# A change to a kernel

A Trainium2 kernel in raw Bass. Each change is traced through the code before it is run; then its result is given, and at the end why.

## The inputs

From the reference program:

~~~python
D_MODEL = 1024
BATCH = 1
SEQ = 512
DEPTH = 2
GRID_W = 64
CTX_LEN = 256
HEAD_DIM = 64
D_MIX = D_MODEL
A_HEADS = D_MIX // (2 * HEAD_DIM)
A_DIM = A_HEADS * HEAD_DIM
B_Q_HEADS = D_MIX // (2 * HEAD_DIM)
B_KV_HEADS = max(1, B_Q_HEADS // 4)
B_Q_DIM = B_Q_HEADS * HEAD_DIM
B_KV_DIM = B_KV_HEADS * HEAD_DIM
C_HEADS = D_MIX // HEAD_DIM
C_DIM = C_HEADS * HEAD_DIM
EVEN_SPLITS = (3 * A_DIM, A_DIM, A_HEADS, A_HEADS, A_HEADS, A_HEADS, B_Q_DIM, B_KV_DIM, B_KV_DIM)
IN_EVEN = sum(EVEN_SPLITS)
IN_ODD = 3 * C_DIM
SHORT_CONV = 3
DELTA_CHUNK = 64
Q_BLOCK = 128
NA_ROWS_MAX = 8
NA_COLS = 16
ROPE_THETA = 10000.0
N_EXPERTS = 16
EXPERT_FF = D_MODEL
EC_CAPACITY = 2
N_EVEN = (DEPTH + 1) // 2
N_ODD = DEPTH // 2
EPS = 1e-6
F32 = jnp.float32
kernel_name = 'hybrid_deltanet_gqa_natten_ecmoe_dit'
~~~

The reference program's inputs, by name, type and shape:

~~~text
x: float32 [1, 512, 1024]
c: float32 [1, 1024]
ctx: float32 [1, 256, 1024]
c_ctx: float32 [1024]
ada_w: float32 [2, 1024, 6144]
ada_b: float32 [2, 6144]
ln1_g: float32 [2, 1024]
ln2_g: float32 [2, 1024]
even_w_in: float32 [1, 1024, 2848]
even_conv_w: float32 [1, 3, 1536]
even_a_log: float32 [1, 2, 8]
even_dt_bias: float32 [1, 2, 8]
even_out_norm_g: float32 [1, 64]
even_q_norm_g: float32 [1, 64]
even_k_norm_g: float32 [1, 64]
even_w_out: float32 [1, 1024, 1024]
odd_w_in: float32 [1, 1024, 3072]
odd_rpb: float32 [1, 16, 15, 31]
odd_w_out: float32 [1, 1024, 1024]
router_w: float32 [2, 1024, 16]
expert_w_gate: float32 [2, 16, 1024, 1024]
expert_w_up: float32 [2, 16, 1024, 1024]
expert_w_down: float32 [2, 16, 1024, 1024]
final_norm_g: float32 [1024]
~~~

## The kernel

This version passes the check below. Parts that the changes do not touch are left out, as marked.

~~~python
from contextlib import ExitStack
import numpy as np
import concourse.bass as bass
from concourse import mybir
from concourse.alu_op_type import AluOpType as ALU
ACT = mybir.ActivationFunctionType
AX = mybir.AxisListType.X
F32 = mybir.dt.float32
P = 128
D = 1024
KT = D // P
CTX, LAT = 256, 512
TOK = CTX + LAT
CT, LT = CTX // P, LAT // P
NT = CT + LT
HD = 64
# ... lines 17 to 25 left out
AK = 2 * AH * HD
CONV_TILES = 3 * AH * HD // P
# ... lines 28 to 56 left out
        first = np.clip(qc - 8, 0, 48)
# ... lines 58 to 97 left out
    def __init__(self, eng, sem):
        self.eng, self.sem, self.count = eng, sem, 0
# ... lines 100 to 109 left out
def bc(ap, shape):
    return ap.broadcast_to(shape)
def build(nc, t, out):
    ctx = ExitStack()
    with ctx:
        def sb(name, words):
            return ctx.enter_context(nc.sbuf_tensor(name + "_sb", [P, words], F32))
        def sem(name):
            return ctx.enter_context(nc.semaphore(name))
        ps = ctx.enter_context(nc.psum_tensor("ps", [P, 8, 512], F32))
        hs = sb("h", NT * D)
        H = hs[:, :].rearrange("p (t d) -> p t d", t=NT)
        ring_t = sb("ring", RING * D)
        ring = ring_t[:, :].rearrange("p (u n) -> p u n", u=RING)
        base_t = sb("base", 321)
        IDENT, ONES, SLOT, PIDX = base_t[:, 0:P], base_t[:, P:2 * P], base_t[:, 256:320], base_t[:, 320:321]
# ... lines 126 to 141 left out
        def region(first, words, pattern=None, **kw):
            assert first + words <= WORK, (first, words, WORK)
            ap = work[:, first:first + words]
            return ap.rearrange(pattern, **kw) if pattern else ap
        gb_rows = nc.dram_tensor("gb_rows", [32, TOK], F32, kind="Internal").ap()
# ... lines 147 to 149 left out
        attn_rows = nc.dram_tensor("attn_rows", [2 * NT, P, AH * P], F32, kind="Internal").ap()
# ... lines 151 to 307 left out
        GB = region(15040, NT * 32, "p (t d w h) -> p t d w h", t=NT, d=2, w=2)
# ... lines 309 to 311 left out
        EG, EK, EGL, GLAST = small(3), small(4), small(5), small(6)
# ... lines 313 to 328 left out
        YC = H
# ... lines 330 to 402 left out
        def v4(ap):
            return ap.rearrange("p (t d h) -> p t d h", t=NT, d=2)
# ... lines 405 to 613 left out
        XS = region(16200, 2 * XW, "p (b n) -> p b n", b=2)
        CV = region(16200 + 2 * XW, 2 * XW, "p (b n) -> p b n", b=2)
        CC = region(7168, 3 * TOK, "p (b n) -> p b n", b=3)
        QKVT = region(20900, NT * 3 * 512, "p (t n) -> p t n", t=NT)
        cv_zero, cv_x, cv_c, cv_s, cv_tr, cv_outd, cv_outa, cv_xc = (sem(n) for n in (
            "cv_zero", "cv_x", "cv_c", "cv_s", "cv_tr", "cv_outd", "cv_outa", "cv_step"))
        def conv_pe(pe):
            def back(c):
# ... lines 622 to 626 left out
                for tt in range(NT):
                    bank, col = (b, (tt - CT) * P) if tt >= CT else (b + 1, tt * P)
                    tr = pe.transpose(ps[:, bank, col:col + P], CC[:, c % 3, tt * P:(tt + 1) * P], IDENT)
# ... lines 630 to 667 left out
        def conv_dve(dve):
# ... lines 669 to 671 left out
            for g in (0, 1 + CTX, XW - 1):
                last = nc.vector.memset(XS[:, :, g:g + 1], 0.0)
            last.then_inc(cv_zero, 1)
            for c in range(CONV_TILES + 2):
                if c < CONV_TILES:
                    dve.wait_ge(cv_x, c + 1)
                    if c >= 2:
                        dve.wait_ge(cv_s, c - 1)
                    y, x, n = CV[:, c % 2, 0:XW - 2], XS[:, c % 2, :], XW - 2
                    step(nc.vector.tensor_scalar(y, x[:, 0:n], CW[:, c, 0:1], None, ALU.mult))
                    step(nc.vector.scalar_tensor_tensor(y, x[:, 1:n + 1], CW[:, c, 1:2], y, ALU.mult, ALU.add))
                    nc.vector.scalar_tensor_tensor(y, x[:, 2:n + 2], CW[:, c, 2:3], y, ALU.mult, ALU.add).then_inc(cv_c, 1)
                if c >= 2:
                    m = c - 2
# ... lines 686 to 718 stand in the diff
        GT_, V32_, G64_, VAB_ = range(4)
        def lp(stage, g, t_, d=1):
# ... lines 721 to 742 stand in the diff
            act.wait_ge(cv_outa, CONV_TILES)
# ... lines 744 to 758 stand in the diff
            step(nc.vector.tensor_scalar(r[:, :, 0, :], r[:, :, 0, :], HD ** -0.5, None, ALU.mult))
            nc.vector.memset(S.rearrange("p d q n -> p (d q n)"), 0.0)
            for tt in range(NT):
                x = QKVT[:, tt, 0:AK].rearrange("p (h d) -> p h d", d=HD)
                nc.vector.tensor_tensor(x, x, bc(DSS[:, 2, tt * 16:tt * 16 + 16].unsqueeze(2), [P, 16, HD]),
                                        ALU.mult).then_inc(dn_qk, 1)
            return step
        def qtr(tt):
            return QKVT[:, tt, 0:512].rearrange("p (q n) -> p q n", q=4)
# ... lines 768 to 800 stand in the diff
                    for h in range(8):
# ... lines 802 to 808 stand in the diff
                n = 2 * g + t_
                pe.wait_ge(dn_la, lv(GT_, g, t_))
                pe.wait_ge(dn_ld, lv(GT_, g, t_))
                for d in range(2):
# ... lines 813 to 822 left out
                mm.then_inc(dn_lp, 1)
            for t_ in range(2):
                n = 2 * g + t_
                pe.wait_ge(dn_la, lv(V32_, g, t_))
                pe.wait_ge(dn_ld, lv(V32_, g, t_))
                pe.wait_ge(dn_wd, g + 1)
                pe.wait_ge(dn_v, 3 * g + 3)
# ... lines 830 to 837 stand in the diff
                n = 2 * g + t_
                for d in range(2):
# ... lines 840 to 851 stand in the diff
            tt, d = ORDER[i]
            if i >= 2:
                pe.wait_ge(dn_cd, cd("s", i - 2))
                pe.wait_ge(dn_ok, i - 1)
            for q in range(4):
                mm = pe.matmul(ps[:, i % 2, q * P:(q + 1) * P], KTR[:, tt, q, :], S[:, d, q, :], start=True, stop=True)
            mm.then_inc(dn_cp, 1)
            for q in range(4):
# ... lines 860 to 867 stand in the diff
                pe.wait_ge(dn_cd, cd("rr", i))
                if i >= 1:
                    pe.wait_ge(dn_cd, cd("vn", i - 1))
                for h in range(8):
                    mm = pe.matmul(ps[:, 4, h * HD:(h + 1) * HD], WX[:, w_slot(tt, d), h, :], RR[:, h, :],
                                   start=True, stop=True)
                mm.then_inc(dn_cp, 1)
                if i + 1 < hi:
                    chunk_first_pe(pe, i + 1)
                pe.wait_ge(dn_cd, cd("vn", i))
                pe.wait_ge(dn_ktl, i + 1)
                if i >= 1:
                    pe.wait_ge(dn_cd, cd("s", i - 1))
                for q in range(4):
                    mm = pe.matmul(ps[:, 5, q * P:(q + 1) * P],
                                   KTL[:, i % 2, 2 * q:2 * q + 2, :].rearrange("p h n -> p (h n)"),
                                   VN[:, 2 * q:2 * q + 2, :].rearrange("p h n -> p (h n)"), start=True, stop=True)
# ... lines 885 to 1004 stand in the diff
            tt, d = ORDER[i]
            v = QKVT[:, tt, AK:AK + 512].rearrange("p (h n) -> p h n", h=8)
            dve.wait_ge(dn_cp, cp("ks", i))
            step(nc.vector.tensor_tensor(RR, ps[:, i % 2, :].rearrange("p (h n) -> p h n", h=8), col(v4(EG)[:, tt, d, :]),
                                         ALU.mult))
            last = nc.vector.tensor_tensor(RR, v, RR, ALU.subtract)
            if d == 1:
# ... lines 1012 to 1110 stand in the diff
            sp.dma_start(AMASK, t["masks"].rearrange("p (d n) -> p d n", d=2)).then_inc(dn_masks, 16)
# ... lines 1112 to 1142 stand in the diff
        og_sq, og_ss, og_rt, og_ok, yt_tr, yt_ok, yt_oka, h_back, op_mm, op_ok, op_x = (sem(n) for n in (
            "og_sq", "og_ss", "og_rt", "og_ok", "yt_tr", "yt_ok", "yt_oka", "h_back", "op_mm", "op_ok", "op_x"))
        OJ = region(6400, 1024, "p (b n) -> p b n", b=2)
        OSS = region(7424, 3 * 48, "p (w n) -> p w n", w=3)
        YT = region(0, KT * TOK, "p (k t) -> p k t", k=KT)
        PROD = region(16200, 4 * 512, "p (b n) -> p b n", b=4)
        def gated_act(act):
            for tt in range(NT):
                if tt == 0:
                    act.wait_ge(dn_ok, len(ORDER))
                if tt >= 2:
                    act.wait_ge(og_ss, tt - 1)
                nc.scalar.activation(OJ[:, tt % 2, :], YC[:, tt, 0:512], ACT.Square).then_inc(og_sq, 1)
# ... lines 1156 to 1170 left out
        def yt_pe(pe):
            pe.wait_ge(og_ok, NT)
            for k in range(KT):
# ... lines 1174 to 1176 left out
                for tt in range(NT):
                    bank, col = (2 * (k % 2) + 1, tt * P) if tt < CT else (2 * (k % 2), (tt - CT) * P)
                    tr = pe.transpose(ps[:, bank, col:col + P], YC[:, tt, k * P:(k + 1) * P], IDENT)
# ... lines 1180 to 1223 left out
        XP = region(6144, 1024, "p (k s) -> p k s", k=KT)
        XSC = region(7168, 512, "p (k s) -> p k s", k=KT)
        HID, HIDC = region(7680, D), region(8704, 512)
# ... lines 1227 to 1231 left out
        LG, AFF = (region(28800 + 96 * i, 96, "p (t e) -> p t e", t=NT) for i in range(2))
        MX = region(29088, 24, "p (w t) -> p w t", w=4)
        XG, XGC = region(13312, D), region(14336, D)
# ... lines 1235 to 1238 left out
        PICKF = region(29768, 2 * CAP_L)
        PICKU = region(29896, CAP_L).bitcast(mybir.dt.uint32)
        TOKL, TOKC = (region(29960 + 8 * i, 8).bitcast(mybir.dt.uint32) for i in range(2))
        WSL, WSC = region(29976, 8), region(29984, 8)
        TOKH, TOKX = (region(29992 + NE * i, NE).bitcast(mybir.dt.uint32) for i in range(2))
        AFFC = region(30040, CT * 48, "p (t e) -> p t e", t=CT)
# ... lines 1245 to 1289 left out
        def pick_dve(dve, l, step):
# ... lines 1291 to 1314 left out
            for r in range(CAP_L // 8):
# ... lines 1316 to 1318 left out
                last = nc.vector.max_index(pick, top, row)
# ... lines 1320 to 1322 left out
            if l == 0:
# ... lines 1324 to 1328 left out
                for n in range(2):
                    to = PICKF[C0:C0 + NE, (2 + n) * CAP_C:(3 + n) * CAP_C]
# ... lines 1331 to 1347 left out
        def rows_sync(sp, l):
            for n, i in enumerate(tiles_of(l)):
                sp.wait_ge(op_x, OP0 * l + 2 * n + 2)
                to = hc_rows[i * P:(i + 1) * P, :] if i < CT else hl_rows[(i - CT) * P:(i - CT + 1) * P, :]
# ... lines 1352 to 1370 left out
        def moe_pe(pe, l, u0):
            def product(p, m, lat_src, ctx_src, bank, bank_c):
                for k in range(KT):
                    us = []
                    for e in range(2):
# ... lines 1376 to 1384 stand in the diff
                    if l == 0:
                        for e in range(2):
                            for n in range(2):
                                g = 32 * (2 * e + n)
# ... lines 1389 to 1397 left out
            def turn_tokens(p):
                pe.wait_ge(mp["got"], 32 * p + 32 if l == 0 else 32 * NPAIR + 16 * p + 16)
                for k in range(KT):
                    tr = pe.transpose(ps[:, k // 4, k % 4 * P:(k % 4 + 1) * P], XG[:, cols(k)], IDENT)
                tr.then_inc(mp["x_mm"], 1)
                if l == 0:
                    for k in range(KT):
                        tr = pe.transpose(ps[:, 4, k * 64:(k + 1) * 64], XGC[0:64, cols(k)], IDENT[0:64, 0:64])
                    tr.then_inc(mp["x_mm"], 1)
            def pair(p):
# ... lines 1408 to 1419 left out
                for half in range(2):
                    pe.wait_ge(mp["hid"], hidden(l, p, half))
                    for k in range(4 * half, 4 * half + 4):
                        tr = pe.transpose(ps[:, 2 + half, k % 4 * P:(k % 4 + 1) * P], HID[:, cols(k)], IDENT)
                    tr.then_inc(mp["ht_mm"], 1)
                if l == 0:
                    pe.wait_ge(mp["hid"], hidden(l, p, 2))
                    for k in range(4):
                        tr = pe.transpose(ps[:, 5, k * P:(k + 1) * P], HIDC[:, cols(k)], IDENT)
# ... lines 1429 to 1992 left out
~~~

## The check

Each version is built for the chip and then run in the instruction-level simulator with its race detector on. The run must end, and the outputs must be finite and agree with the reference within bounds. A version can fail by a data race, a semaphore race, a deadlock, NaN or inf, wrong values, a read of memory that it has not written, or a refusal by the build. The simulator fills memory that was never written with NaN and refuses most reads of bytes that still belong to an earlier tile. The race detector takes semaphore waits and drains, with what follows from them, as order. Queue order serves between TensorE's matmuls and transposes, except in the row-tile case below; on another engine it does not order a compute instruction's write after an earlier compute instruction's read, whatever the distance. It also counts as data races, when nothing orders them, two engines on one PSUM bank and 32-partition quadrant, reads included; two matmuls from different row tiles of one tiling mode into one bank and quadrant; and two Pool instructions in which different Q7 cores both read or both write the same 16 partitions, the cores being counted from each operand's start partition. A wait on an engine's compute instruction covers its earlier compute instructions. Most reads of SBUF or PSUM bytes last written under another tensor's name are refused, padding included.

## Change 1, to the kernel above

~~~diff
--- before.py
+++ after.py
@@ -686,33 +686,44 @@
                     dve.wait_ge(cv_tr, m + 1)
                     nc.vector.tensor_copy(QKVT[:, CT:NT, m * P:(m + 1) * P],
                                           ps[:, 4 + 2 * (m % 2), :].rearrange("p (t n) -> p t n", n=P)).then_inc(cv_outd, 1)
-        GROUPS = [(0, 1), (2, 3), (4, 5)]
+        GROUPS = [(0, 1), (2, 5), (3, 4)]
         PREP = [(tt, d) for pair in GROUPS for tt in pair for d in range(2)]
         ORDER = [(0, 0), (1, 1), (1, 0), (0, 1), (2, 0), (5, 1), (3, 0), (4, 1), (4, 0), (3, 1), (5, 0), (2, 1)]
+        RUNS = [(0, 4), (4, 6), (6, 12)]
         FIRST = 4
         def heads(first, n=P):
             return region(first, 8 * n, "p (h n) -> p h n", h=8)
-        RM = region(0, 4096, "p (s h n) -> p s h n", s=4, h=8)
-        EB = region(4096, 3 * 1024, "p (b h n) -> p b h n", b=3, h=8)
+        WX = ring_t[:, :].rearrange("p (s h n) -> p s h n", s=8, h=8)
+        RMS = [region(0, 4096, "p (s h n) -> p s h n", s=4, h=8), WX[:, 4:8]]
+        GT = region(19288, 1024, "p (t n) -> p t n", t=2)
+        EBS = [heads(4096), heads(5120), heads(6144), heads(19288)]
         VLO = region(7168, 1024, "p (m n) -> p m n", m=32)
         NB = region(8192, 1024, "p (c r) -> p c r", c=32)
-        T64 = region(8192, 1024, "p (t h n) -> p t h n", t=2, h=8)
+        T64S = [H[:, 0:2, 0:512].rearrange("p t (h n) -> p t h n", h=8)] + [
+            region(first, 1024, "p (t h n) -> p t h n", t=2, h=8) for first in (4096, 8192)]
         WB = region(9216, 1024, "p (i c) -> p i c", i=32)
         VUP = region(10240, 1024, "p (m n) -> p m n", m=32)
         OUTER = region(11264, 256)
         AMASK = region(11520, 256, "p (d n) -> p d n", d=2)
         KTR = region(16200, NT * 512, "p (t q n) -> p t q n", t=NT, q=4)
-        GT = region(19272, 1024, "p (t n) -> p t n", t=2)
         S = region(30504, 1024, "p (d q n) -> p d q n", d=2, q=4)
         DO = heads(31528, HD)
-        ATB = region(0, 2048, "p (b h n) -> p b h n", b=2, h=8)
-        RR, VN = heads(2048, HD), heads(2560, HD)
-        KTL = region(3072, 1024, "p (b h n) -> p b h n", b=2, h=8)
-        WX = ring_t[:, :].rearrange("p (s h n) -> p s h n", s=8, h=8)
-        DJ = region(0, 2048, "p (b n) -> p b n", b=2)
-        DSS = region(2048, 96 * 3, "p (w n) -> p w n", w=3)
+        ATB = region(5120, 2048, "p (b h n) -> p b h n", b=2, h=8)
+        RR, VN = heads(7168, HD), heads(7680, HD)
+        KTL = region(10240, 1024, "p (b h n) -> p b h n", b=2, h=8)
+        DSS = region(20312, 96 * 3, "p (w n) -> p w n", w=3)
+        def DJ(tt):
+            return H[:, 2 + 2 * (tt % 2):4 + 2 * (tt % 2), 0:512]
+        def RM(g):
+            return RMS[g % 2]
+        def EB(n):
+            return EBS[n % 4]
+        def attn(i, h):
+            if i < FIRST:
+                return H[:, 2 + 2 * (i % 2) + h // 4, h % 4 * P:(h % 4 + 1) * P]
+            return ATB[:, i % 2, h, :]
         dn_sq, dn_ss, dn_rt, dn_qk, dn_zero, dn_masks, dn_step = (sem("dn_" + n) for n in "sq ss rt qk zero masks step".split())
-        dn_grow, dn_spill = ([sem(f"dn_{n}{b}") for b in range(3)] for n in ("grow", "spill"))
+        dn_grow, dn_spill = ([sem(f"dn_{n}{b}") for b in range(4)] for n in ("grow", "spill"))
         dn_back = [sem(f"dn_back{b}") for b in range(2)]
         (dn_e, dn_rb, dn_t, dn_kt, dn_qt, dn_rm, dn_eye, dn_v, dn_wd, dn_lp, dn_la, dn_ld, dn_cp, dn_cd, dn_ktl, dn_ok) = (
             sem("dn_" + n) for n in "e rb t kt qt rm eye v wd lp la ld cp cd ktl ok".split())
@@ -721,22 +732,28 @@
             return 12 * g + ((t_ + 1, 2 + t_ + 1)[stage] if stage < G64_ else 4 * (stage - 1) + 2 * t_ + d + 1)
         def lv(stage, g, t_):
             return 8 * g + 2 * stage + t_ + 1
+        def first_of(i):
+            return i in [lo for lo, _ in RUNS]
         def last_of(i):
-            return i in (FIRST - 1, 11)
+            return i + 1 in [hi for _, hi in RUNS]
         def cp(what, i):
-            first = 5 * i if i in (0, FIRST) else 5 * i - 2
+            first = 5 * i if first_of(i) else 5 * i - 2
             return {"ks": first + 1, "qs": first + 2, "x": 5 * i + 3, "sm": 5 * i + (4 if last_of(i) else 6),
                     "av": 5 * i + (5 if last_of(i) else 7)}[what]
         def cd(what, i):
-            return {"rr": 3 * i + 1 if i in (0, FIRST) else 3 * i, "vn": 3 * i + 2,
+            return {"rr": 3 * i + 1 if first_of(i) else 3 * i, "vn": 3 * i + 2,
                     "s": 3 * i + (3 if last_of(i) else 4)}[what]
         def w_slots(g):
             return 4 if g == 2 else 0
         def w_slot(tt, d):
-            g = tt // 2
-            return w_slots(g) + 2 * (tt % 2) + d
-        def g64(s):
-            return H[:, 2 + s, 0:512].rearrange("p (h n) -> p h n", h=8)
+            g = [tt in pair for pair in GROUPS].index(True)
+            return w_slots(g) + 2 * GROUPS[g].index(tt) + d
+        def g64(g, s):
+            if g < 2 or s < 2:
+                at = H[:, (2 if g < 2 else 3) + s, 0:512]
+            else:
+                at = region(4096 + 512 * (s - 2), 512)
+            return at.rearrange("p (h n) -> p h n", h=8)
         def dnorm_act(act):
             act.wait_ge(cv_tr, CONV_TILES)
             act.wait_ge(cv_outd, CONV_TILES)
@@ -744,15 +761,15 @@
             for tt in range(NT):
                 if tt >= 2:
                     act.wait_ge(dn_ss, tt - 1)
-                nc.scalar.activation(DJ[:, tt % 2, :], QKVT[:, tt, 0:AK], ACT.Square).then_inc(dn_sq, 1)
+                nc.scalar.activation(DJ(tt), QKVT[:, tt, 0:AK].rearrange("p (w n) -> p w n", w=2), ACT.Square).then_inc(dn_sq, 1)
             act.wait_ge(dn_ss, NT)
             nc.scalar.activation(DSS[:, 1, :], DSS[:, 0, :], ACT.Sqrt, bias=EPSC).then_inc(dn_rt, 1)
         def dnorm_dve(dve):
             step = Chain(dve, dn_step)
             for tt in range(NT):
                 dve.wait_ge(dn_sq, tt + 1)
-                nc.vector.tensor_reduce(DSS[:, 0, tt * 16:tt * 16 + 16], DJ[:, tt % 2, :].rearrange(
-                    "p (h d) -> p h d", d=HD), AX, ALU.add).then_inc(dn_ss, 1)
+                nc.vector.tensor_reduce(DSS[:, 0, tt * 16:tt * 16 + 16].rearrange("p (w h) -> p w h", w=2),
+                                        DJ(tt).rearrange("p w (h d) -> p w h d", d=HD), AX, ALU.add).then_inc(dn_ss, 1)
             dve.wait_ge(dn_rt, 1)
             r = DSS[:, 2, :].rearrange("p (t w h) -> p t w h", t=NT, w=2)
             step(nc.vector.reciprocal(DSS[:, 2, :], DSS[:, 1, :]))
@@ -768,33 +785,42 @@
         def kq_both(tt, rows, q):
             k, qq = KTR[rows, tt, q, :], qtr(tt)[rows, q, :]
             return bass.AP(k.tensor, k.offset, [k.ap[0], [qq.offset - k.offset, 2], [1, P]])
-        def gram_view(w):
-            g = ps[:, 2:6, :].rearrange("p (e b) (x w n) -> p (b x) e w n", e=2, x=2, w=2)
+        def gram_bank(t_, h):
+            return 4 - 4 * t_ + 2 * (h % 2) + h // 4
+        def gram_view(t_, w):
+            g = ps[:, 4 - 4 * t_:8 - 4 * t_, :].rearrange("p (e b) (x w n) -> p (b x) e w n", e=2, x=2, w=2)
             return g[:, :, :, w, :]
         def prep_pe(pe, g):
+            if g == 0:
+                pe.wait_ge(dn_qk, NT)
+                pe.wait_ge(cv_outd, CONV_TILES)
+                pe.wait_ge(cv_outa, CONV_TILES)
+            elif g == 2:
+                pe.wait_ge(dn_ok, FIRST)
             for t_, tt in enumerate(GROUPS[g]):
-                n = 2 * g + t_
-                if n == 0:
-                    pe.wait_ge(dn_qk, NT)
-                    pe.wait_ge(cv_outd, CONV_TILES)
-                    pe.wait_ge(cv_outa, CONV_TILES)
-                else:
-                    pe.wait_ge(dn_kt, n)
-                    pe.wait_ge(dn_qt, n)
-                    pe.wait_ge(dn_rm, 4 * n)
+                if g == 1:
+                    pe.wait_ge(dn_rm, 4 * (t_ + 1))
                 for c in range(8):
-                    tr = pe.transpose(ps[:, 3 - c // 4, c % 4 * P:(c % 4 + 1) * P], QKVT[:, tt, c * P:(c + 1) * P], IDENT)
+                    bank = gram_bank(t_, 0) + (1 if c < 4 else 0)
+                    tr = pe.transpose(ps[:, bank, c % 4 * P:(c % 4 + 1) * P], QKVT[:, tt, c * P:(c + 1) * P], IDENT)
                 tr.then_inc(dn_t, 1)
-                pe.wait_ge(dn_kt, n + 1)
-                pe.wait_ge(dn_qt, n + 1)
+            for t_, tt in enumerate(GROUPS[g]):
+                pe.wait_ge(dn_kt, 2 * g + t_ + 1)
+                pe.wait_ge(dn_qt, 2 * g + t_ + 1)
                 for h in range(8):
                     r = slice(64 * (h % 2), 64 * (h % 2) + 64)
-                    mm = pe.matmul(ps[:, 2 + 2 * (h % 2) + h // 4, h // 2 % 2 * 256:h // 2 % 2 * 256 + 256],
-                                   KTR[r, tt, h // 2, :], kq_both(tt, r, h // 2), start=True, stop=True)
+                    o = h // 2 % 2 * 256
+                    mm = pe.matmul(ps[:, gram_bank(t_, h), o:o + 256], KTR[r, tt, h // 2, :], kq_both(tt, r, h // 2),
+                                   start=True, stop=True)
                 mm.then_inc(dn_t, 1)
-        LBANK = [(6, 7), (0, 1)]
+        LBANK = [(4, 5), (6, 7)]
         def levels_pe(pe, g):
+            rm, t64 = RM(g), T64S[g]
             pe.wait_ge(dn_v, 3 * g + 2)
+            if g < 2:
+                pe.wait_ge(dn_rm, 8 * (g + 1) + 4)
+            else:
+                pe.wait_ge(dn_ok, RUNS[1][1])
             for t_ in range(2):
                 for d in range(2):
                     s = 2 * t_ + d
@@ -802,7 +828,7 @@
                         for b in range(2):
                             a, c = slice(64 * b, 64 * b + 32), slice(64 * b + 32, 64 * b + 64)
                             o = d * 256 + h * 32
-                            mm = pe.matmul(ps[c, LBANK[t_][b], o:o + 32], RM[a, s, h, c], VLO[a, 8 * s + h, :],
+                            mm = pe.matmul(ps[c, LBANK[t_][b], o:o + 32], rm[a, s, h, c], VLO[a, 8 * s + h, :],
                                            start=True, stop=True)
                 mm.then_inc(dn_lp, 1)
             for t_ in range(2):
@@ -830,8 +856,8 @@
                 for d in range(2):
                     s = 2 * t_ + d
                     for h in range(8):
-                        low = T64[0:64, t_, h, :] if d == 0 else WX[0:64, w_slots(g) + s, h, 0:64]
-                        mm = pe.matmul(ps[64:128, LBANK[t_][d], h * 64:h * 64 + 64], RM[0:64, s, h, 64:128], low,
+                        low = t64[0:64, t_, h, :] if d == 0 else WX[0:64, w_slots(g) + s, h, 0:64]
+                        mm = pe.matmul(ps[64:128, LBANK[t_][d], h * 64:h * 64 + 64], rm[0:64, s, h, 64:128], low,
                                        start=True, stop=True)
                     mm.then_inc(dn_lp, 1)
             for t_ in range(2):
@@ -840,12 +866,12 @@
                     s = 2 * t_ + d
                     pe.wait_ge((dn_la, dn_ld)[d], lv(G64_, g, t_))
                     for h in range(8):
-                        gg = g64(s)[64:128, h, :]
+                        gg = g64(g, s)[64:128, h, :]
                         if d == 0:
                             mm = pe.matmul(ps[0:64, LBANK[t_][d], h * 64:h * 64 + 64], gg,
                                            WX[64:128, w_slots(g) + s, h, 64:128], start=True, stop=True)
                         else:
-                            mm = pe.matmul(ps[64:128, LBANK[t_][d], h * 64:h * 64 + 64], T64[64:128, t_, h, :], gg,
+                            mm = pe.matmul(ps[64:128, LBANK[t_][d], h * 64:h * 64 + 64], t64[64:128, t_, h, :], gg,
                                            start=True, stop=True)
                     mm.then_inc(dn_lp, 1)
         def chunk_first_pe(pe, i):
@@ -860,8 +886,11 @@
                 mm = pe.matmul(ps[:, 2 + i % 2, q * P:(q + 1) * P], qtr(tt)[:, q, :], S[:, d, q, :], start=True, stop=True)
             mm.then_inc(dn_cp, 1)
         def chunks_pe(pe, lo, hi):
-            pe.wait_ge(dn_la, lv(VAB_, 0 if lo == 0 else 2, 1))
-            pe.wait_ge(dn_ld, lv(VAB_, 0 if lo == 0 else 2, 1))
+            g = RUNS.index((lo, hi))
+            pe.wait_ge(dn_la, lv(VAB_, g, 1))
+            pe.wait_ge(dn_ld, lv(VAB_, g, 1))
+            if g < 2:
+                pe.wait_ge(dn_rm, 8 * (g + 2))
             chunk_first_pe(pe, lo)
             for i in range(lo, hi):
                 tt, d = ORDER[i]
@@ -885,120 +914,144 @@
                 mm.then_inc(dn_cp, 1)
                 pe.wait_ge(dn_back[i % 2], 16 * (i // 2 + 1))
                 for h in range(8):
-                    mm = pe.matmul(ps[:, 6 + i % 2, h * HD:(h + 1) * HD], ATB[:, i % 2, h, :], VN[:, h, :],
+                    mm = pe.matmul(ps[:, 6 + i % 2, h * HD:(h + 1) * HD], attn(i, h), VN[:, h, :],
                                    start=True, stop=True)
                 mm.then_inc(dn_cp, 1)
         def dn_pe(pe):
             prep_pe(pe, 0)
+            prep_pe(pe, 1)
             levels_pe(pe, 0)
-            chunks_pe(pe, 0, FIRST)
-            pe.wait_ge(dn_ok, FIRST)
-            for g in range(1, 3):
-                prep_pe(pe, g)
-                levels_pe(pe, g)
-            chunks_pe(pe, FIRST, 12)
+            chunks_pe(pe, *RUNS[0])
+            prep_pe(pe, 2)
+            levels_pe(pe, 1)
+            chunks_pe(pe, *RUNS[1])
+            levels_pe(pe, 2)
+            chunks_pe(pe, *RUNS[2])
         def decay_act(act, n):
             tt, d = PREP[n]
-            e = EB[:, n % 3]
-            act.wait_ge(dn_grow[n % 3], 16 * (n // 3 + 1))
+            e = EB(n)
+            act.wait_ge(dn_grow[n % 4], 16 * (n // 4 + 1))
             for h in range(8):
                 last = nc.scalar.activation(e[:, h, :], e[:, h, :], ACT.Abs, bias=GB[:, tt, d, 0, h:h + 1], scale=-1.0)
             last.then_inc(dn_e, 1)
             act.wait_ge(dn_e, 2 * n + 1)
             nc.scalar.activation(e, e, ACT.Exp, scale=-1.0).then_inc(dn_e, 1)
-        def keys_act(act, n):
-            tt = GROUPS[n // 2][n % 2]
-            act.wait_ge(dn_t, 2 * n + 1)
-            nc.scalar.copy(KTR[:, tt].rearrange("p q n -> p (q n)"), ps[:, 2, :]).then_inc(dn_kt, 1)
+        def turned_act(act, n):
+            g, t_ = n // 2, n % 2
+            tt = GROUPS[g][t_]
+            act.wait_ge(dn_t, 4 * g + t_ + 1)
+            nc.scalar.copy(KTR[:, tt].rearrange("p q n -> p (q n)"), ps[:, gram_bank(t_, 0), :]).then_inc(dn_kt, 1)
+            nc.scalar.copy(QKVT[:, tt, 0:512], ps[:, gram_bank(t_, 0) + 1, :]).then_inc(dn_qt, 1)
         def pair_psum(rows, bank, d):
             return ps[rows, bank, d * 256:d * 256 + 256].rearrange("p (h n) -> p h n", h=8)
         def diag(v, s):
             return v.rearrange("p (t d h) n -> p d t h n", t=2, d=2)[:, s]
         def levels_act(act, g):
+            t64 = T64S[g]
             act.wait_ge(dn_v, 3 * g + 2)
+            if g == 1:
+                act.wait_ge(dn_spill[0], 16 * 3)
             w = WX[:, w_slots(g):w_slots(g) + 4].rearrange("p (t d) h n -> p d t h n", d=2)
             for b in range(2):
                 r = slice(32 * b, 32 * b + 32)
-                nc.scalar.copy(T64[r, :, :, 32 * b:32 * b + 32], diag(VLO, 0)[r])
+                nc.scalar.copy(t64[r, :, :, 32 * b:32 * b + 32], diag(VLO, 0)[r])
                 r = slice(64 + 32 * b, 96 + 32 * b)
-                nc.scalar.copy(T64[r, :, :, 32 * b:32 * b + 32], diag(VUP, 1)[r])
+                nc.scalar.copy(t64[r, :, :, 32 * b:32 * b + 32], diag(VUP, 1)[r])
+            if g < 2:
+                act.wait_ge(dn_spill[3], 16 * (g + 2))
             for t_ in range(2):
                 act.wait_ge(dn_lp, lp(GT_, g, t_))
                 nc.scalar.activation(GT[32:64, t_, :], ps[32:64, LBANK[t_][0], :], ACT.Copy, scale=-1.0).then_inc(dn_la, 1)
             for t_ in range(2):
                 act.wait_ge(dn_lp, lp(V32_, g, t_))
                 nc.scalar.copy(w[0:32, 0, t_, :, 32:64], pair_psum(slice(0, 32), LBANK[t_][0], 0))
-                nc.scalar.copy(T64[32:64, t_, :, 0:32], pair_psum(slice(32, 64), LBANK[t_][0], 0))
+                nc.scalar.copy(t64[32:64, t_, :, 0:32], pair_psum(slice(32, 64), LBANK[t_][0], 0))
                 nc.scalar.copy(w[32:64, 1, t_, :, 0:32], pair_psum(slice(32, 64), LBANK[t_][0], 1)).then_inc(dn_la, 1)
             for t_ in range(2):
                 act.wait_ge(dn_lp, lp(G64_, g, t_, 0))
-                nc.scalar.activation(g64(2 * t_)[64:128].rearrange("p h n -> p (h n)"), ps[64:128, LBANK[t_][0], :],
+                nc.scalar.activation(g64(g, 2 * t_)[64:128].rearrange("p h n -> p (h n)"), ps[64:128, LBANK[t_][0], :],
                                      ACT.Copy, scale=-1.0).then_inc(dn_la, 1)
             for t_ in range(2):
                 act.wait_ge(dn_lp, lp(VAB_, g, t_, 0))
                 nc.scalar.copy(w[0:64, 0, t_, :, 64:128],
                                ps[0:64, LBANK[t_][0], :].rearrange("p (h n) -> p h n", h=8)).then_inc(dn_la, 1)
         def dn_act(act):
-            for g in range(3):
-                decay_act(act, 4 * g)
-                decay_act(act, 4 * g + 1)
-                keys_act(act, 2 * g)
-                decay_act(act, 4 * g + 2)
-                keys_act(act, 2 * g + 1)
-                decay_act(act, 4 * g + 3)
-                levels_act(act, g)
+            decay_act(act, 0)
+            decay_act(act, 1)
+            turned_act(act, 0)
+            turned_act(act, 1)
+            decay_act(act, 2)
+            decay_act(act, 3)
+            turned_act(act, 2)
+            turned_act(act, 3)
+            for n in range(4, 8):
+                decay_act(act, n)
+            levels_act(act, 0)
+            for n in range(8, 12):
+                decay_act(act, n)
+            turned_act(act, 4)
+            turned_act(act, 5)
+            levels_act(act, 1)
+            levels_act(act, 2)
         def prep_dve(dve, g):
-            for t_, tt in enumerate(GROUPS[g]):
-                n = 2 * g + t_
-                dve.wait_ge(dn_t, 2 * n + 1)
-                nc.vector.tensor_copy(QKVT[:, tt, 0:512], ps[:, 3, :]).then_inc(dn_qt, 1)
-                dve.wait_ge(dn_t, 2 * n + 2)
+            for t_ in range(2):
+                dve.wait_ge(dn_t, 4 * g + t_ + 3)
                 for d in range(2):
-                    m = 2 * n + d
+                    m = 4 * g + 2 * t_ + d
                     dve.wait_ge(dn_rb, 2 * m + 1)
-                    r = RM[:, m % 4].rearrange("p (b e) n -> p b e n", e=2)
-                    nc.vector.tensor_tensor(r, gram_view(0), r, ALU.mult).then_inc(dn_rm, 1)
+                    r = RM(g)[:, m % 4].rearrange("p (b e) n -> p b e n", e=2)
+                    nc.vector.tensor_tensor(r, gram_view(t_, 0), r, ALU.mult).then_inc(dn_rm, 1)
                     dve.wait_ge(dn_rb, 2 * m + 2)
-                    e = EB[:, m % 3].rearrange("p (b e) n -> p b e n", e=2)
-                    nc.vector.tensor_tensor(e, gram_view(1), e, ALU.mult).then_inc(dn_rm, 1)
-        def invert_dve(dve, g, step):
-            dve.wait_ge(dn_rm, 8 * (g + 1))
-            dve.wait_ge(dn_eye, 2 * (g + 1))
-            for b in range(4):
-                r = slice(32 * b, 32 * b + 32)
-                blocks = RM[r, :, :, 32 * b:32 * b + 32].rearrange("p s h c -> p c (s h)")
-                last = nc.vector.transpose(NB[r], blocks)
-            step(last)
-            for j in range(31):
-                k = 31 - j
-                o = OUTER[:, 0:k * (j + 1)].rearrange("p (i c) -> p i c", i=k)
-                step(nc.vector.tensor_tensor(o, bc(NB[:, j + 1:32, j:j + 1], [P, k, j + 1]),
-                                             bc(WB[:, j:j + 1, 0:j + 1], [P, k, j + 1]), ALU.mult))
-                step(nc.vector.tensor_tensor(WB[:, j + 1:32, 0:j + 1], WB[:, j + 1:32, 0:j + 1], o, ALU.subtract))
-            nc.vector.transpose(VLO.rearrange("p m c -> p c m"), WB.rearrange("p i c -> p c i")).then_inc(dn_v, 1)
-            nc.vector.transpose(VUP.rearrange("p m i -> p i m"), WB).then_inc(dn_v, 1)
-            nc.vector.memset(T64[0:32, :, :, 32:64], 0.0)
-            nc.vector.memset(T64[96:128, :, :, 0:32], 0.0).then_inc(dn_v, 1)
-        def levels_dve(dve, g):
+                    e = EB(m).rearrange("p (b e) n -> p b e n", e=2)
+                    nc.vector.tensor_tensor(e, gram_view(t_, 1), e, ALU.mult).then_inc(dn_rm, 1)
+        class Inverse:
+            def __init__(self, dve, g, step):
+                self.g, self.step, self.done = g, step, 0
+                dve.wait_ge(dn_rm, 8 * (g + 1))
+                dve.wait_ge(dn_eye, 2 * (g + 1))
+                for b in range(4):
+                    r = slice(32 * b, 32 * b + 32)
+                    blocks = RM(g)[r, :, :, 32 * b:32 * b + 32].rearrange("p s h c -> p c (s h)")
+                    last = nc.vector.transpose(NB[r], blocks)
+                step(last)
+            def steps(self, count):
+                for j in range(self.done, min(self.done + count, 31)):
+                    k = 31 - j
+                    o = OUTER[:, 0:k * (j + 1)].rearrange("p (i c) -> p i c", i=k)
+                    self.step(nc.vector.tensor_tensor(o, bc(NB[:, j + 1:32, j:j + 1], [P, k, j + 1]),
+                                                      bc(WB[:, j:j + 1, 0:j + 1], [P, k, j + 1]), ALU.mult))
+                    self.step(nc.vector.tensor_tensor(WB[:, j + 1:32, 0:j + 1], WB[:, j + 1:32, 0:j + 1], o, ALU.subtract))
+                    self.done = j + 1
+            def end(self):
+                self.steps(31)
+                nc.vector.transpose(VLO.rearrange("p m c -> p c m"), WB.rearrange("p i c -> p c i")).then_inc(dn_v, 1)
+                nc.vector.transpose(VUP.rearrange("p m i -> p i m"), WB).then_inc(dn_v, 1)
+        def levels_zero_dve(dve, g):
+            if g == 1:
+                dve.wait_ge(dn_spill[0], 16 * 3)
+            nc.vector.memset(T64S[g][0:32, :, :, 32:64], 0.0)
+            nc.vector.memset(T64S[g][96:128, :, :, 0:32], 0.0).then_inc(dn_v, 1)
+        def levels_dve(dve, g, stage):
+            t64 = T64S[g]
             w = WX[:, w_slots(g):w_slots(g) + 4].rearrange("p (t d) h n -> p d t h n", d=2)
+            if stage == GT_ and g < 2:
+                dve.wait_ge(dn_spill[3], 16 * (g + 2))
             for t_ in range(2):
-                dve.wait_ge(dn_lp, lp(GT_, g, t_))
-                nc.vector.tensor_scalar(GT[96:128, t_, :], ps[96:128, LBANK[t_][1], :], -1.0, None, ALU.mult) \
-                    .then_inc(dn_ld, 1)
-            for t_ in range(2):
-                dve.wait_ge(dn_lp, lp(V32_, g, t_))
-                nc.vector.tensor_copy(w[64:96, 0, t_, :, 96:128], pair_psum(slice(64, 96), LBANK[t_][1], 0))
-                nc.vector.tensor_copy(T64[64:96, t_, :, 32:64], pair_psum(slice(64, 96), LBANK[t_][1], 1))
-                nc.vector.tensor_copy(w[96:128, 1, t_, :, 64:96], pair_psum(slice(96, 128), LBANK[t_][1], 1)) \
-                    .then_inc(dn_ld, 1)
-            for t_ in range(2):
-                dve.wait_ge(dn_lp, lp(G64_, g, t_, 1))
-                nc.vector.tensor_scalar(g64(2 * t_ + 1)[64:128].rearrange("p h n -> p (h n)"), ps[64:128, LBANK[t_][1], :],
-                                        -1.0, None, ALU.mult).then_inc(dn_ld, 1)
-            for t_ in range(2):
-                dve.wait_ge(dn_lp, lp(VAB_, g, t_, 1))
-                nc.vector.tensor_copy(w[64:128, 1, t_, :, 0:64],
-                                      ps[64:128, LBANK[t_][1], :].rearrange("p (h n) -> p h n", h=8)).then_inc(dn_ld, 1)
+                dve.wait_ge(dn_lp, lp(stage, g, t_))
+                if stage == GT_:
+                    nc.vector.tensor_scalar(GT[96:128, t_, :], ps[96:128, LBANK[t_][1], :], -1.0, None, ALU.mult) \
+                        .then_inc(dn_ld, 1)
+                elif stage == V32_:
+                    nc.vector.tensor_copy(w[64:96, 0, t_, :, 96:128], pair_psum(slice(64, 96), LBANK[t_][1], 0))
+                    nc.vector.tensor_copy(t64[64:96, t_, :, 32:64], pair_psum(slice(64, 96), LBANK[t_][1], 1))
+                    nc.vector.tensor_copy(w[96:128, 1, t_, :, 64:96], pair_psum(slice(96, 128), LBANK[t_][1], 1)) \
+                        .then_inc(dn_ld, 1)
+                elif stage == G64_:
+                    nc.vector.tensor_scalar(g64(g, 2 * t_ + 1)[64:128].rearrange("p h n -> p (h n)"),
+                                            ps[64:128, LBANK[t_][1], :], -1.0, None, ALU.mult).then_inc(dn_ld, 1)
+                else:
+                    nc.vector.tensor_copy(w[64:128, 1, t_, :, 0:64],
+                                          ps[64:128, LBANK[t_][1], :].rearrange("p (h n) -> p h n", h=8)).then_inc(dn_ld, 1)
         def col(v):
             return bc(v.unsqueeze(2), [P, 8, HD])
         def chunk_rest_dve(dve, i, step):
@@ -1012,99 +1065,131 @@
                 step(last)
                 last = nc.vector.tensor_tensor(RR, RR, col(GB[:, tt, d, 1, :]), ALU.mult)
             last.then_inc(dn_cd, 1)
-        def chunks_dve(dve, lo, hi, step):
-            if lo > 0:
-                dve.wait_ge(dn_la, lv(VAB_, 2, 1))
+        def chunk_new_dve(dve, i, step):
+            tt, d = ORDER[i]
+            dve.wait_ge(dn_cp, cp("x", i))
+            x = ps[:, 4, :].rearrange("p (h n) -> p h n", h=8)
+            if d == 0:
+                nc.vector.tensor_tensor(VN, x, col(GB[:, tt, d, 1, :]), ALU.mult).then_inc(dn_cd, 1)
+            else:
+                nc.vector.tensor_copy(VN, x).then_inc(dn_cd, 1)
+            dve.wait_ge(dn_cp, cp("qs", i))
+            s8 = S[:, d].rearrange("p q (r n) -> p (q r) n", r=2)
+            step(nc.vector.tensor_tensor(s8, s8, col(v4(EGL)[:, tt, d, :]), ALU.mult))
+        def chunk_end_dve(dve, i, step):
+            tt, d = ORDER[i]
+            dve.wait_ge(dn_cp, cp("sm", i))
+            for par in range(2):
+                r = slice(64 * par, 64 * par + 64)
+                last = nc.vector.tensor_tensor(S[r, d, :, r], S[r, d, :, r],
+                                               ps[r, 5, :].rearrange("p (q n) -> p q n", q=4)[:, :, r], ALU.add)
+            last.then_inc(dn_cd, 1)
+            step(nc.vector.tensor_tensor(DO, ps[:, 2 + i % 2, :].rearrange("p (h n) -> p h n", h=8),
+                                         col(v4(EG)[:, tt, d, :]), ALU.mult))
+            dve.wait_ge(dn_cp, cp("av", i))
+            o = YC[:, tt, 0:512]
+            flat = DO.rearrange("p h n -> p (h n)")
+            if tt not in [a for a, _ in ORDER[:i]]:
+                nc.vector.tensor_tensor(o, ps[:, 6 + i % 2, :], flat, ALU.add).then_inc(dn_ok, 1)
+            else:
+                step(nc.vector.tensor_tensor(flat, ps[:, 6 + i % 2, :], flat, ALU.add))
+                nc.vector.tensor_tensor(o, flat, o, ALU.add).then_inc(dn_ok, 1)
+        def chunks_dve(dve, run, step, inverse, between):
+            lo, hi = RUNS[run]
+            dve.wait_ge(dn_la, lv(VAB_, run, 1))
             chunk_rest_dve(dve, lo, step)
             for i in range(lo, hi):
-                tt, d = ORDER[i]
-                dve.wait_ge(dn_cp, cp("x", i))
-                x = ps[:, 4, :].rearrange("p (h n) -> p h n", h=8)
-                if d == 0:
-                    nc.vector.tensor_tensor(VN, x, col(GB[:, tt, d, 1, :]), ALU.mult).then_inc(dn_cd, 1)
-                else:
-                    nc.vector.tensor_copy(VN, x).then_inc(dn_cd, 1)
-                dve.wait_ge(dn_cp, cp("qs", i))
-                s8 = S[:, d].rearrange("p q (r n) -> p (q r) n", r=2)
-                step(nc.vector.tensor_tensor(s8, s8, col(v4(EGL)[:, tt, d, :]), ALU.mult))
+                inverse.steps(between)
+                chunk_new_dve(dve, i, step)
                 if i + 1 < hi:
                     chunk_rest_dve(dve, i + 1, step)
-                dve.wait_ge(dn_cp, cp("sm", i))
-                for par in range(2):
-                    r = slice(64 * par, 64 * par + 64)
-                    last = nc.vector.tensor_tensor(S[r, d, :, r], S[r, d, :, r],
-                                                   ps[r, 5, :].rearrange("p (q n) -> p q n", q=4)[:, :, r], ALU.add)
-                last.then_inc(dn_cd, 1)
-                step(nc.vector.tensor_tensor(DO, ps[:, 2 + i % 2, :].rearrange("p (h n) -> p h n", h=8),
-                                             col(v4(EG)[:, tt, d, :]), ALU.mult))
-                dve.wait_ge(dn_cp, cp("av", i))
-                o = YC[:, tt, 0:512]
-                flat = DO.rearrange("p h n -> p (h n)")
-                if tt not in [a for a, _ in ORDER[:i]]:
-                    nc.vector.tensor_tensor(o, ps[:, 6 + i % 2, :], flat, ALU.add).then_inc(dn_ok, 1)
-                else:
-                    step(nc.vector.tensor_tensor(flat, ps[:, 6 + i % 2, :], flat, ALU.add))
-                    nc.vector.tensor_tensor(o, flat, o, ALU.add).then_inc(dn_ok, 1)
+                inverse.steps(between)
+                chunk_end_dve(dve, i, step)
         def dn_dve(dve, step):
-            for g in range(3):
-                prep_dve(dve, g)
-                invert_dve(dve, g, step)
-                levels_dve(dve, g)
-                if g == 0:
-                    chunks_dve(dve, 0, FIRST, step)
-            chunks_dve(dve, FIRST, 12, step)
+            prep_dve(dve, 0)
+            inverse = Inverse(dve, 0, step)
+            inverse.end()
+            for g in range(2):
+                levels_zero_dve(dve, g)
+                prep_dve(dve, g + 1)
+                inverse = Inverse(dve, g + 1, step)
+                for stage in range(4):
+                    inverse.steps(5)
+                    levels_dve(dve, g, stage)
+                chunks_dve(dve, g, step, inverse, 1 if g == 0 else 2)
+                inverse.end()
+            levels_zero_dve(dve, 2)
+            for stage in range(4):
+                levels_dve(dve, 2, stage)
+            chunks_dve(dve, 2, step, inverse, 0)
         def eye_pool(pool, g):
             if g > 0:
-                pool.wait_ge(dn_v, 3 * g)
+                pool.wait_ge(dn_v, 3 * g - 1)
             nc.gpsimd.memset(WB.rearrange("p i c -> p (i c)"), 0.0).then_inc(dn_eye, 1)
             pool.wait_ge(dn_eye, 2 * g + 1)
             flat = WB.rearrange("p i c -> p (i c)")
             first = flat[:, 0:32]
             nc.gpsimd.memset(bass.AP(first.tensor, first.offset, [first.ap[0], [33, 32]]), 1.0).then_inc(dn_eye, 1)
-        def prep_pool(pool, g):
-            for n in range(4 * g, 4 * g + 4):
-                tt, d = PREP[n]
-                e = EB[:, n % 3]
-                pool.wait_ge(dn_e, 2 * n + 2)
-                nc.gpsimd.tensor_tensor(RM[:, n % 4], e, bc(GB[:, tt, d, 1, :].unsqueeze(2), [P, 8, P]), ALU.mult) \
-                    .then_inc(dn_rb, 1)
-                pool.wait_ge(dn_rb, 2 * n + 1)
-                nc.gpsimd.tensor_tensor(e, e, bc(AMASK[:, d, :].unsqueeze(1), [P, 8, P]), ALU.mult).then_inc(dn_rb, 1)
+        def prep_pool(pool, n):
+            tt, d = PREP[n]
+            e = EB(n)
+            pool.wait_ge(dn_e, 2 * n + 2)
+            nc.gpsimd.tensor_tensor(RM(n // 4)[:, n % 4], e, bc(GB[:, tt, d, 1, :].unsqueeze(2), [P, 8, P]), ALU.mult) \
+                .then_inc(dn_rb, 1)
+            pool.wait_ge(dn_rb, 2 * n + 1)
+            nc.gpsimd.tensor_tensor(e, e, bc(AMASK[:, d, :].unsqueeze(1), [P, 8, P]), ALU.mult).then_inc(dn_rb, 1)
         def levels_pool(pool, g):
             pool.wait_ge(dn_v, 3 * g + 2)
+            pool.wait_ge(dn_zero, g // 2 + 1)
+            pool.wait_ge(dn_eye, 2 * min(g + 2, 3))
             w = WX[:, w_slots(g):w_slots(g) + 4].rearrange("p (t d) h n -> p d t h n", d=2)
             for b in range(4):
                 r = slice(32 * b, 32 * b + 32)
                 for d in range(2):
                     last = nc.gpsimd.tensor_copy(w[r, d, :, :, 32 * b:32 * b + 32], diag((VUP, VLO)[d], d)[r])
             last.then_inc(dn_wd, 1)
-        def chunks_pool(pool, lo, hi):
-            for i in range(lo, hi):
-                tt, d = ORDER[i]
-                if i == lo:
-                    pool.wait_ge(dn_la, lv(VAB_, 0 if lo == 0 else 2, 1))
-                    pool.wait_ge(dn_ld, lv(VAB_, 0 if lo == 0 else 2, 1))
-                if i >= 2:
-                    pool.wait_ge(dn_cp, cp("sm", i - 2))
-                k = QKVT[:, tt, 512:1024].rearrange("p (h n) -> p h n", h=8)
-                nc.gpsimd.tensor_tensor(KTL[:, i % 2], k, col(v4(EK)[:, tt, d, :]), ALU.mult).then_inc(dn_ktl, 1)
+        def keys_pool(pool, i):
+            tt, d = ORDER[i]
+            if first_of(i):
+                g = [lo for lo, _ in RUNS].index(i)
+                pool.wait_ge(dn_la, lv(VAB_, g, 1))
+                pool.wait_ge(dn_ld, lv(VAB_, g, 1))
+            if i >= 2:
+                pool.wait_ge(dn_cp, cp("sm", i - 2))
+            k = QKVT[:, tt, 512:1024].rearrange("p (h n) -> p h n", h=8)
+            nc.gpsimd.tensor_tensor(KTL[:, i % 2], k, col(v4(EK)[:, tt, d, :]), ALU.mult).then_inc(dn_ktl, 1)
+        def zero_pool(first):
+            nc.gpsimd.memset(ring_t[:, first * 1024:(first + 4) * 1024], 0.0).then_inc(dn_zero, 1)
         def dn_pool(pool):
             pool.wait_ge(w_free, U_CONV + CONV_TILES)
-            pool.wait_ge(dn_qk, NT)
-            nc.gpsimd.memset(ring_t[:, :], 0.0).then_inc(dn_zero, 1)
             pool.wait_ge(dn_masks, 16)
-            for g in range(3):
-                if g == 1:
-                    pool.wait_ge(dn_ok, FIRST)
-                if g == 2:
-                    pool.wait_ge(dn_la, lv(VAB_, 1, 1))
-                    pool.wait_ge(dn_ld, lv(VAB_, 1, 1))
-                eye_pool(pool, g)
-                prep_pool(pool, g)
-                levels_pool(pool, g)
-                if g == 0:
-                    chunks_pool(pool, 0, FIRST)
-            chunks_pool(pool, FIRST, 12)
+            for n in range(4):
+                prep_pool(pool, n)
+            pool.wait_ge(cv_tr, CONV_TILES)
+            eye_pool(pool, 0)
+            zero_pool(0)
+            for n in range(4, 8):
+                prep_pool(pool, n)
+            eye_pool(pool, 1)
+            levels_pool(pool, 0)
+            keys_pool(pool, 0)
+            keys_pool(pool, 1)
+            pool.wait_ge(dn_lp, lp(G64_, 0, 1, 1))
+            prep_pool(pool, 8)
+            keys_pool(pool, 2)
+            prep_pool(pool, 9)
+            keys_pool(pool, 3)
+            prep_pool(pool, 10)
+            prep_pool(pool, 11)
+            eye_pool(pool, 2)
+            levels_pool(pool, 1)
+            keys_pool(pool, 4)
+            keys_pool(pool, 5)
+            pool.wait_ge(dn_lp, lp(G64_, 1, 1, 1))
+            zero_pool(4)
+            levels_pool(pool, 2)
+            for i in range(6, 12):
+                keys_pool(pool, i)
         def dn_sync(sp):
             sp.wait_ge(w_free, U_CONV + CONV_TILES)
             sp.wait_ge(gq_pv, ITEMS)
@@ -1112,31 +1197,36 @@
             sp.wait_ge(g_rows, 16)
             def decay(n):
                 tt, d = PREP[n]
-                sp.dma_start(EB[:, n % 3], gb_rows[16 * d:16 * d + 8, tt * P:(tt + 1) * P].partition_broadcast(P)) \
-                    .then_inc(dn_grow[n % 3], 16)
+                if n == 11:
+                    sp.wait_ge(dn_lp, lp(V32_, 0, 1))
+                sp.dma_start(EB(n), gb_rows[16 * d:16 * d + 8, tt * P:(tt + 1) * P].partition_broadcast(P)) \
+                    .then_inc(dn_grow[n % 4], 16)
             def spill(n):
                 sp.wait_ge(dn_rm, 2 * n + 2)
-                sp.dma_start(attn_rows[n], EB[:, n % 3].rearrange("p h n -> p (h n)")).then_inc(dn_spill[n % 3], 16)
-                sp.wait_ge(dn_spill[n % 3], 16 * (n // 3 + 1))
-                if n + 3 < 12:
-                    decay(n + 3)
+                sp.dma_start(attn_rows[n], EB(n).rearrange("p h n -> p (h n)")).then_inc(dn_spill[n % 4], 16)
+                sp.wait_ge(dn_spill[n % 4], 16 * (n // 4 + 1))
+                if n + 4 < 12:
+                    decay(n + 4)
             def back(i):
                 if i >= 2:
                     sp.wait_ge(dn_cp, cp("av", i - 2))
-                sp.dma_start(ATB[:, i % 2].rearrange("p h n -> p (h n)"), attn_rows[PREP.index(ORDER[i])]) \
+                to = ATB[:, i % 2].rearrange("p h n -> p (h n)").rearrange("p (t n) -> p t n", t=2)
+                if i < FIRST:
+                    to = H[:, 2 + 2 * (i % 2):4 + 2 * (i % 2), 0:512]
+                sp.dma_start(to, attn_rows[PREP.index(ORDER[i])].rearrange("p (t n) -> p t n", t=2)) \
                     .then_inc(dn_back[i % 2], 16)
-            for n in range(3):
+            for n in range(4):
+                if n == 3:
+                    sp.wait_ge(cv_s, CONV_TILES)
                 decay(n)
-            for n in range(4):
+            for n in range(8):
                 spill(n)
             sp.wait_ge(dn_la, lv(VAB_, 0, 1))
             sp.wait_ge(dn_ld, lv(VAB_, 0, 1))
             for i in range(FIRST):
                 back(i)
-            for n in range(4, 12):
+            for n in range(8, 12):
                 spill(n)
-            sp.wait_ge(dn_la, lv(VAB_, 2, 1))
-            sp.wait_ge(dn_ld, lv(VAB_, 2, 1))
             for i in range(FIRST, 12):
                 back(i)
             sp.wait_ge(dn_cp, cp("x", 11))
@@ -1376,9 +1466,11 @@
                         rows, land = place(k // 2 * 2 + e)
                         pe.wait_ge(land, 16 * (u0 // RING + 3 * (NPAIR * l + p) + m + 1))
                         us.append(rows[:, k % 2, :])
+                    wide = 32 if l == 0 else 64
                     for n in range(2):
-                        for e in range(2):
-                            mm = pe.matmul(ps[64 * e:64 * e + 64, bank + n, :], lat_src[:, k, 64 * e:64 * e + 64],
+                        for g in range(0, P, wide):
+                            e = g // 64
+                            mm = pe.matmul(ps[g:g + wide, bank + n, :], lat_src[:, k, g:g + wide],
                                            us[e][:, n * 512:(n + 1) * 512], start=(k == 0), stop=(k == KT - 1))
                             if l == 1 and n == 1 and k % 2 == 1:
                                 mm.then_inc(mp["x_free"], 1)
~~~

### Trace

1. The diff, hunk by hunk.
 - GROUPS becomes (0,1),(2,5),(3,4) and RUNS (0,4),(4,6),(6,12). RM gets two homes, `work` words 0–4096 and WX slots 4–7. EB has four buffers (4096, 5120, 6144, 19288). T64, GT, ATB, RR/VN, KTL, DSS and DJ move. `dn_grow` and `dn_spill` have four entries.
 - `lp`/`lv` stay; `cp`/`cd`, `w_slot` and `g64` follow runs and groups.
 - dnorm: squares go to H tiles 2–5.
 - PE: Gram banks are 4–7 for t_=0 and 0–3 for t_=1; LBANK is (4,5),(6,7); order is prep 0, prep 1, levels 0, run 0, prep 2, levels 1, run 1, levels 2, run 2.
 - ACT: `turned_act` copies keys and queries. DVE: the inverse is interleaved with levels and chunks. Pool and SP are reordered.
 - MoE: 32-wide column tiles when l == 0.

2. Spaces. CV ends at 16200 + 4·771 = 19284, if XW = 771 as the memset columns 0, 1 + CTX, XW − 1 suggest. EB3 and GT hold 19288–20312, DSS 20312–20600, QKVT starts at 20900. KTR ends at 19272. RR and VN (7168–8192) lie on VLO, KTL (10240–11264) on VUP, ATB on EB1 and EB2. Nothing overruns by the printed numbers.

3. Gram banks. With h = 4b+2x+e, `gram_bank` gives 4−4t_+2e+b, and `gram_view` unpacks `(e b)` the same way. Even and odd heads, which use row tiles 0 and 64, go to different banks. `dn_t` per group is two transposes then two Grams, matching `4 * g + t_ + 1` on ACT and `4 * g + t_ + 3` on DVE.

4. Can prep 1 on PE overwrite group 0's Grams? Its transposes wait for `dn_rm` 4, then 8. DVE makes four increments per t_, so banks 4–7 and then 0–3 have been read. Levels 0 waits for `dn_rm` 12, which frees 4–7 of group 1; run 0 waits for 16, which frees 0–3. Those lines close it.

5. Start-up by hand. ACT decays n=0,1, turns tiles 0 and 1, decays 2,3. Pool's `prep_pool` 0–3 raises `dn_rb` to 8; DVE `prep_dve(0)` raises `dn_rm` to 8. SP `spill(0)` needs `dn_rm` 2, sends the buffer, and issues `decay(4)`; likewise up to `decay(7)`. DVE then runs the first inverse (`dn_eye` 2) and raises `dn_v` to 2. Nothing is stuck here.

6. DVE, g=0 in `dn_dve`. `levels_zero_dve(dve, 0)` has no spill wait and raises `dn_v` to 3. `prep_dve(dve, 1)` does m=4..7, so `dn_rm` reaches 16. Its inputs: `dn_rb` 9–16 from Pool after `eye_pool(0)` and `zero_pool(0)`, and `dn_t` 7, 8 from PE. All are reachable.

7. Does GT collide with EB3? GT writes of group 0 wait for `dn_spill[3]` ≥ 32, which is n=3 and n=7; `spill(7)` needs `dn_rm` 16, available after step 6. `decay(11)` waits for `lp(V32_, 0, 1)` = 4, by which PE has read GT. SP posts spill 7 before that wait, so there is no cycle.

8. Run 0. SP waits for VAB of group 0, then does back 0–3 into H tiles 2–5, where g64(0) has been read by then. Pool keys 0–3 wait for VAB 0, which follows PE's `dn_wd` wait, so VUP is free. DVE waits for `cp("av", 3)` before `inverse.end()` rewrites VLO over RR/VN and VUP over KTL. `dn_v` becomes 5. Ordered.

9. DVE, g=1. The first call is `levels_zero_dve(dve, 1)`, with `if g == 1: dve.wait_ge(dn_spill[0], 16 * 3)`, i.e. 48, before it clears T64S[1] at 4096 (EB0). Who raises `dn_spill[0]`? Only `spill(n)` with n % 4 == 0: n=0 gives 16, n=4 gives 32, n=8 gives 48.

10. `spill(8)` begins with `sp.wait_ge(dn_rm, 2 * n + 2)`, which is 18. `dn_rm` is incremented by the two products per m in `prep_dve`: m=0–3 gives 8, m=4–7 gives 16. The 17th and 18th come from m=8, the first trip of `prep_dve(dve, 2)`.

11. Where does that stand? In `dn_dve` the loop body is `levels_zero_dve(dve, g)` and then `prep_dve(dve, g + 1)`. For g=1 the wait for spill 8 precedes `prep_dve(dve, 2)` on the same engine. The Trainium skill's PSUM page states that the VectorE queue is strict FIFO, so the product for m=8 cannot pass the blocked memset.

12. Could another line free it? The other engines print no `dn_rm` or `dn_spill` increment. ACT's `levels_act(1)` waits for the same 48, behind `dn_v` 5; ACT's `turned_act` and decay 8 do precede it and can finish. PE reaches `levels_pe(1)` and waits for `dn_rm` 20. SP sits at `dn_rm` 18 with the counter at 16. DVE sits at `dn_spill[0]` 48 with the counter at 32. The cycle DVE → SP → DVE is closed on every schedule.

13. Remaining places, briefly. Pool's `prep_pool(8)` waits for `lp(G64_, 0, 1, 1)` = 8, the last PE read of RM(0). `eye_pool(1)` waits for `dn_v` 2, after both transposes of WB. In the MoE hunk, `wide` = 64 for l == 1 keeps two `x_free` increments per k; for l == 0 four 32-column tiles at partitions 0, 32, 64, 96 pair with e = g // 64, all K=128. No fault shows there.

14. Weighing. Earlier accesses in the group 0 path are ordered by the lines quoted; earlier use of words 0–4096 and 20312–20600 lies in parts left out. The cycle of steps 9–12 is certain and comes after run 0. The forecast is a hang, with DVE at the spill wait and SP at `dn_rm` 18.

Verdict before the run: it deadlocks (chance of passing: 3 in 100).

### Result

The version deadlocked.

~~~text
DeadlockException: Deadlock detected!
simulate(): machine quiescent with 46 timeline(s) still parked — deadlock:
  core 0 I-11575: parked on SemWait { wait: SyncWait { sync_type: semaphore, id: 183, ant_name: Some("dn_spill0"), wait_mode: sem_ge_imm, wait_value: Some(48), wait_reg: None }, receive_overhead_ns: 7 }
  core 0 I-13737: parked on SemWait { wait: SyncWait { sync_type: semaphore, id: 183, ant_name: Some("dn_spill0"), wait_mode: sem_ge_imm, wait_value: Some(48), wait_reg: None }, receive_overhead_ns: 8 }
  core 0 I-14640: parked on SemWait { wait: SyncWait { sync_type: semaphore, id: 199, ant_name: Some("dn_la"), wait_mode: sem_ge_imm, wait_value: Some(16), wait_reg: None }, receive_overhead_ns: 8 }
  core 0 I-3334: parked on SemWait { wait: SyncWait { sync_type: semaphore, id: 194, ant_name: Some("dn_rm"), wait_mode: sem_ge_imm, wait_value: Some(20), wait_reg: None }, receive_overhead_ns: 29 }
[cut]
~~~

## Trying a fix

Steps 9 to 12 found this fault: the two waits for `dn_spill0` at 48 and the wait for `dn_rm` at 20 are theirs. The repair must let `prep_dve(dve, 2)` precede the DVE wait in `levels_zero_dve(dve, 1)`. The message is cut after four entries.

~~~diff
--- before.py
+++ after.py
@@ -1111,6 +1111,6 @@
             inverse.end()
             for g in range(2):
+                prep_dve(dve, g + 1)
                 levels_zero_dve(dve, g)
-                prep_dve(dve, g + 1)
                 inverse = Inverse(dve, g + 1, step)
                 for stage in range(4):
~~~

With the swap, DVE raises `dn_rm` to 24 before waiting for spill 8, and SP can finish spills 8 to 11. The new order needs `dn_rb` 24 and `dn_t` 12; both follow from run 0 and need no memset of `levels_zero_dve(dve, 1)`. For g=0 the memset is only needed at `dn_v` 3, before PE's V32 stage. Spill 11 also frees GT's words. The risk is a race later in groups 1 and 2, or over regions whose earlier use is left out. Chance of passing: 82 in 100.

The patched version failed with a data race.

~~~text
RaceCondition: Single-core race (core 0)
WRITE(ring_sb) without proper synchronization with prior op WRITE(ring_sb) which is Pool instruction #63, but this WRITE is only synchronized with Pool instructions through #62.
Prior Instruction I-14645 :  PL Memset wait:S[dn_lp]>=20 out=[dt.float32@ring_sb_set+4096:[[8192, 128], [1, 4096]]] mode=Const constant=0  update:S[dn_zero]++1
Current Instruction I-11791 : DVE TensorCopy wait:S[dn_lp]>=27 out=[dt.float32@ring_sb_set+528480:[[8192, 32], [128, 8], [1, 32]]] in=[dt.float32@ps_set+264704:[[4096, 32], [1, 256]]] 
~~~

### A second try, on top of the first

The deadlock is gone; a race that it hid shows. Pool instruction #63 is `zero_pool(4)`, which clears ring words 4096 to 8191 (WX slots 4 to 7). The current write starts at 528480 = 64 * 8192 + 4096 + 96, and its `dn_lp` 27 is `lp(V32_, 2, 0)`: the DVE copy into `w[64:96, 0, 0, :, 96:128]`. PE waits for `dn_wd` only before the G64 stage, so `dn_lp` 27 proves nothing about the memset. Group 0's clear is covered by later `dn_rb` waits; the split of the clear left the second half uncovered. ACT's V32 copies into `w` have the same gap. A wait for `dn_zero` 2 on PE before the levels of group 2 orders both engines through `dn_lp`.

~~~diff
--- before.py
+++ after.py
@@ -822,4 +822,5 @@
             else:
                 pe.wait_ge(dn_ok, RUNS[1][1])
+                pe.wait_ge(dn_zero, 2)
             for t_ in range(2):
                 for d in range(2):
~~~

Every matmul of `levels_pe(pe, 2)` then follows the second clear, and all DVE and ACT writes to slots 4 to 7 wait for its `dn_lp` counts. Pool reaches the clear after `keys_pool(pool, 5)` and `dn_lp` 20, both available before PE ends run 1, so no cycle arises; `dn_zero` never passes 2. What remains is a later race in run 2, in the reuse of ATB, RR and VN words, or in the MoE hunk. Chance of passing: 80 in 100.

The patched version passed the check.

The run confirms both patches together on this check; no run tested the second alone, and the patched version was not run on a chip. They cure the deadlock and the race. The PE wait orders slightly more than needed: the group 2 GT matmuls can no longer overlap the clear, while waits before the V32 copies on ACT and DVE would do. The first forecast's "before PE's V32 stage" is false: `dn_v` 3 gates G64. The second forecast's "all DVE and ACT writes to slots 4 to 7" holds for group 2's writes only: DVE's group 1 products in RM(1) lie in the same slots and come before the clear.

## Why change 1 failed

Before the change, `invert_dve` cleared T64 after the group's `prep_dve` and waited for no spill. T64S[1] now lies on EB0, so its clear needs spill 8, and an in-order engine must first issue the products that this spill needs.

The second rule: a clear must be ordered before every later access to the same words, on whatever engine. One memset of the whole ring once came before all `prep_pool` calls, and `dn_rb` carried that order to DVE. `zero_pool(4)` now follows the last of them, so its order has to be waited for.

A chip would hang too: the code sets the cycle, and the Trainium skill's PSUM page gives VectorE a strict FIFO queue (not run on a chip).

The trace in hindsight. The forecast of a hang was right, and steps 9 to 12 decided it.

The trace did not compare `zero_pool(4)` with the V32 copies of group 2. Step 13 passes over that clear, and the race showed only when the deadlock was gone.

Step 13 is false where it says l == 1 "keeps two `x_free` increments per k": the condition is `l == 1 and n == 1 and k % 2 == 1`, so two come on each odd k and none on an even k. This touches neither fault.

Step 7's "PE has read GT" at count 4 rests on left-out PE lines.

To carry over. When buffers are reused and an in-order engine's calls are reordered, take each new wait, find the increment that brings it to its value, and check that nothing that increment needs is issued later on the waiting engine. When a clear is split or moved later, check again that every later read or write of the cleared words, on any engine, is ordered after it, directly or through another engine's wait.
